# A change to a kernel

A Trainium2 kernel in Tile. Each change is traced through the code before it is run; then its result is given, and at the end why.

## The inputs

From the reference program:

~~~python
D_MODEL = 1024
BATCH = 1
SEQ = 128
DEPTH = 2
DEC_BATCH = 1
DEC_SEQ = 1024
PAST_LEN = 128
GRID_W = 64
N_HEADS = 8
N_KV_HEADS = 2
HEAD_DIM = 64
ATTN_WIDTH = N_HEADS * HEAD_DIM
KV_WIDTH = N_KV_HEADS * HEAD_DIM
CONV_WIDTH = D_MODEL // 4
CONV_GROUPS = 4
CONV_KSIZE = 31
HYENA_WIDTH = D_MODEL // 4
HYENA_ORDER = 2
HYENA_SHORT = 3
HYENA_POS_BANDS = 16
HYENA_POS_DIM = 1 + 2 * HYENA_POS_BANDS
HYENA_FILTER_HIDDEN = 64
HYENA_MIN_DECAY = math.log(1e-2) / 1.5
HYENA_MAX_DECAY = math.log(1e-2) / 0.3
MIX_WIDTH = ATTN_WIDTH + CONV_WIDTH + HYENA_WIDTH
IN_WIDTH = ATTN_WIDTH + 2 * KV_WIDTH + 2 * CONV_WIDTH + (HYENA_ORDER + 1) * HYENA_WIDTH
IN_SPLITS = (ATTN_WIDTH, ATTN_WIDTH + KV_WIDTH, ATTN_WIDTH + 2 * KV_WIDTH,
             ATTN_WIDTH + 2 * KV_WIDTH + 2 * CONV_WIDTH)
FFN_DIM = 2816
FFN_KSIZE = 3
ROPE_BASE = 10000.0
NORM_EPS = 1e-6
Q_BLOCK = 128
kernel_name = "hybrid_conv_gqa_hyena_prefix_dit_step"
~~~

The reference program's inputs, by name, type and shape:

~~~text
x_prompt: float32 [1, 128, 1024]
x_sample: float32 [1, 1024, 1024]
cache_k: float32 [1, 2, 128, 2, 64]
cache_v: float32 [1, 2, 128, 2, 64]
c: float32 [1, 1024]
c_ctx: float32 [1024]
norm1: float32 [2, 1024]
norm2: float32 [2, 1024]
w_mod: float32 [2, 1024, 6144]
b_mod: float32 [2, 6144]
w_in: float32 [2, 1024, 2048]
q_norm: float32 [2, 64]
k_norm: float32 [2, 64]
conv_dw_w: float32 [2, 31, 256]
conv_dw_b: float32 [2, 256]
conv_gn_w: float32 [2, 256]
conv_gn_b: float32 [2, 256]
conv_pw_w: float32 [2, 256, 256]
conv_pw_b: float32 [2, 256]
hy_short_w: float32 [2, 3, 768]
hy_short_b: float32 [2, 768]
hy_f_w1: float32 [2, 33, 64]
hy_f_b1: float32 [2, 64]
hy_f_w2: float32 [2, 64, 64]
hy_f_b2: float32 [2, 64]
hy_f_w3: float32 [2, 64, 1024]
hy_f_b3: float32 [2, 1024]
hy_freq: float32 [2, 64]
hy_bias: float32 [2, 2, 256]
w_o: float32 [2, 1024, 1024]
ffn_w_up: float32 [2, 1024, 5632]
ffn_dw_w: float32 [2, 3, 5632]
ffn_dw_b: float32 [2, 5632]
ffn_w_down: float32 [2, 2816, 1024]
final_norm: float32 [1024]
~~~

## The kernel

This version passes the check below. Parts that the changes do not touch are left out, as marked.

~~~python
import math
from contextlib import ExitStack
import numpy as np
import concourse.bass as bass
import concourse.tile as tile
from concourse import mybir
F32 = mybir.dt.float32
F32R = mybir.dt.float32r
AF = mybir.ActivationFunctionType
ALU = mybir.AluOpType
AX = mybir.AxisListType
DM = 1024
NP = 128
L = 1024
NT = NP + L
DEPTH = 2
EPS = 1e-6
SQH = math.sqrt(0.5)
SEG = [(0, 384), (384, 768), (768, 1152)]
PARTS = {0: [(0, 0, 128), (1, 128, 384)], 1: [(1, 384, 768)], 2: [(1, 768, 1152)]}
V_N1, V_N2, V_BMOD, V_QN, V_KN, V_CW, V_CB, V_GW, V_GB, V_PB = 0, 8, 16, 64, 65, 66, 128, 130, 132, 134
V_SW, V_SB, V_FW, V_FB, V_FN, NV = 136, 154, 160, 292, 336, 344
RESIDUES = [0, 4, 2, 6, 1, 5, 3, 7]
PAIRS = [(0, 4), (2, 6), (1, 3), (5, 7)]
MIX = [6, 7, 4, 5, 0, 1, 2, 3]
def _split(a):
    a = np.asarray(a, np.float64)
    m, e = np.frexp(a)
    hi = np.ldexp(np.round(m * 4096.0) / 4096.0, e)
    lo = a - hi
    m, e = np.frexp(lo)
    lo = np.ldexp(np.round(m * 4096.0) / 4096.0, e)
    return hi.astype(np.float32), lo.astype(np.float32)
def _constants():
# ... lines 35 to 43 left out
    def pack(mats, pairs):
        out = []
        for pr in pairs:
            h = [_split(m) for r in pr for m in mats[r]]
            out.append(np.concatenate([x[0] for x in h] + [x[1] for x in h], axis=1))
        return np.stack(out)
# ... lines 50 to 54 left out
        o.append(np.concatenate([x[0] for x in h] + [x[1] for x in h], axis=1))
# ... lines 56 to 60 left out
    z, win = [], []
    delta = np.abs(np.linspace(math.log(1e-2) / 1.5, math.log(1e-2) / 0.3, 256, dtype=np.float32))
    for n in (NP, L):
        t = np.linspace(0.0, 1.0, n, dtype=np.float32)[:, None]
        w = np.float32(2.0 * math.pi) * np.arange(n, dtype=np.float32)[:, None] / np.float32(n)
        b = np.linspace(1e-4, 15, 16, dtype=np.float32)[None, :]
        z.append(np.concatenate([t, np.cos(b * w), np.sin(-b * w)], axis=-1).T)
        win.append(np.exp(-t * delta[None, :]))
    c["ztab"] = np.concatenate(z, axis=1).astype(np.float32)
    ws = win[1].reshape(128, 8, 256)
    c["win"] = np.concatenate([ws, win[0][:, None, :]], axis=1).astype(np.float32).reshape(128, 9 * 256)
    inv_f = np.float32(10000.0) ** (-np.arange(0, 32, 2, dtype=np.float32) / np.float32(32))
    t = np.arange(L)
    cs = np.zeros((128, 2, L), np.float32)
    for d in range(64):
        pos = (t // 64 if d < 32 else t % 64).astype(np.float32)
        ang = pos * inv_f[d % 16]
        cs[d, 0] = cs[d + 64, 0] = np.cos(ang)
# ... lines 79 to 81 left out
    m = np.zeros((128, 260), np.float32)
# ... lines 83 to 88 left out
    c["cst"] = m
    return c
P3_PRIO, P4_PRIO, FIN_PRIO = (75, 45), (170, 140), (170, 120, 0)
SEGF = [(0, 386, 0, 386), (386, 770, 386, 770), (770, 1154, 770, 1152)]
P2_TAPS, TAPS_PRIO = 6, 300
SIDE_TAPS = 10
ORDER = [([10, 11, 12, 13, 14, 15, 0, 4, 5, 1, 8, 6, 9, 7, 2, 3], 9), ([10, 11, 12, 13, 14, 15, 0, 4, 5, 1, 8, 6, 9, 7, 2, 3], 9)]
MX_LAG = 1
def MX_NOW(j, half):
    return j == 0 and half == 0
class Kern:
    def __init__(self, ctx, tc, ins, outs, dbg=None):
        self.tc, self.nc, self.i, self.o = tc, tc.nc, ins, outs
        self.dbg = dbg or {}
        self.one = ctx.enter_context(tc.tile_pool(name="one", bufs=1))
        self.wp = ctx.enter_context(tc.tile_pool(name="wp", bufs=2))
        self.sm = ctx.enter_context(tc.tile_pool(name="sm", bufs=2))
        self.dp = ctx.enter_context(tc.tile_pool(name="dp", bufs=1, space=bass.MemoryType.DRAM))
        self.pa = ctx.enter_context(tc.tile_pool(name="pa", bufs=1, space=bass.MemoryType.PSUM))
        self.n = 0
        self.kept = {}
        self.wl_eng = tc.nc.gpsimd
        self.norm_pool = (2, 5)
    def uid(self):
        self.n += 1
        return self.n
    def ring(self, ctx, name, m, t, side=None):
        r = {}
        if m:
            r["m"] = self.pool(ctx, name + "m", m, side)
        r["t"] = self.psum(ctx, name + "t", t, side)
        return r
    def psum(self, ctx, name, bufs, side=None):
        return ctx.enter_context(self.tc.tile_pool(name=name, bufs=bufs, space=bass.MemoryType.PSUM, side=side, reuse_waits="tile"))
    def use(self, r):
        self.r = r
    def stream(self, gen, r):
        while True:
            old, self.r = self.r, r
            try:
                x = next(gen, Kern)
            finally:
                self.r = old
            if x is Kern:
                return
            yield x
    def pool(self, ctx, name, bufs, side=None):
        return ctx.enter_context(self.tc.tile_pool(name=name, bufs=bufs, side=side, reuse_waits="tile"))
    def M(self, name, dt=F32):
        return self.r["m"].tile([128, 512], dt, tag="m", name=name)
    def T(self, name):
        return self.r["t"].tile([128, 512], F32, tag="t", name=name)
    def N(self, name, tag, bufs, dt=F32):
        return (self.rp if tag == "rp" else self.np).tile([128, 384], dt, tag=tag, name=name, bufs=bufs)
    def A(self, name):
        return self.pa.tile([128, 512], F32, tag="t", name=name)
    def small(self, shape, name, dt=F32, bufs=2):
        return self.sm.tile(shape, dt, tag=name, name=name, bufs=bufs)
    def dram(self, shape, name):
        return self.dp.tile(shape, F32, name=name, tag=name)
    def dump(self, name, ap, off=None):
        if name in self.dbg:
            d = self.dbg[name]
            self.nc.sync.dma_start(d if off is None else off(d), ap)
    def act(self, out, in_, f=AF.Identity, **k):
        return self.nc.scalar.activation(out, in_, f, **k)
    def tt(self, out, a, b, op, eng=None):
        return (eng or self.nc.vector).tensor_tensor(out, a, b, op=op)
    def add(self, out, a, b, eng=None):
        return self.tt(out, a, b, ALU.add, eng)
    def sub(self, out, a, b, eng=None):
        return self.tt(out, a, b, ALU.subtract, eng)
    def mul(self, out, a, b, eng=None):
        return self.tt(out, a, b, ALU.mult, eng)
    def stt(self, out, a, s, b, op0, op1, eng=None):
        return (eng or self.nc.vector).scalar_tensor_tensor(out, a, s, b, op0=op0, op1=op1)
    def hilo(self, hi, lo, src, hi_eng="act", lo_eng=None):
        if hi_eng == "act":
            self.nc.scalar.copy(hi, src)
        else:
            hi_eng.tensor_copy(hi, src)
        self.tt(lo, src, hi.bitcast(F32), ALU.subtract, lo_eng)
    def mm(self, out, l, r, start, stop):
        self.nc.tensor.matmul(out, l, r, start=start, stop=stop)
    def mm3(self, out, lh, ll, rh, rl, start, stop):
        self.mm(out, lh, rh, start, False)
        self.mm(out, lh, rl, False, False)
        self.mm(out, ll, rh, False, stop)
    def tr(self, out, in_):
        n = in_.shape[0]
        self.nc.tensor.transpose(out, in_, self.ident[:n, :n])
    def const(self, out, name, k):
        if (name, k) in self.kept:
            self.nc.sync.dma_start(out.bitcast(F32), self.kept[name, k][:])
        else:
            self.nc.gpsimd.dma_start(out, self.i[name][k])
            d = self.kept[name, k] = self.dram(list(out.shape), f"{name}{k}r")
            self.nc.sync.dma_start(d[:], out.bitcast(F32))
    def wload(self, src):
        nc = self.nc
        raw = self.wp.tile([128, 512], F32, tag="wr", name="wraw", bufs=2)
        wh = self.wp.tile([128, 512], F32R, tag="wh", name="whi", bufs=4)
        wl = self.wp.tile([128, 512], F32R, tag="wl", name="wlo", bufs=4)
        nc.sync.dma_start(raw[:], src)
        self.hilo(wh[:], wl[:], raw[:], lo_eng=self.wl_eng)
        return wh, wl
    def wqueue(self, srcs, ahead=2, prio=0):
        q, got, pos = list(srcs), [], [0]
        def get(more=ahead):
            k = pos[0]
            pos[0] += 1
            while len(got) < min(len(q), k + 1 + more):
                with self.tc.high_priority(offset=prio):
                    got.append(self.wload(q[len(got)]))
            w, got[k] = got[k], None
            return w
        return get
    def dense(self, w, xh, xl, name, by_seg=False, order=range(8), segs=SEG, tick=None):
        ts = [self.T(name) for _ in segs]
        def part(h, wh, wl, t, a, b):
            for k in range(4):
                n = 4 * h + k
                c = order[n]
                self.mm3(t[:, : b - a], wh[:, 128 * k : 128 * k + 128], wl[:, 128 * k : 128 * k + 128],
                         xh[c][:, a:b], xl[c][:, a:b], n == 0, n == 7)
# ... lines 214 to 218 left out
        else:
            for h in range(2):
                wp = w()
                for n, (t, (a, b)) in enumerate(zip(ts, segs)):
                    part(h, *wp, t, a, b)
                    if tick is not None:
                        tick(3 * h + n)
        return ts
    def setup(self):
        nc, i = self.nc, self.i
        cst = self.one.tile([128, 260], F32, name="cst")
        nc.sync.dma_start(cst[:], i["cst"])
        self.ident, self.blk, self.sel, self.inv1k = cst[:, :128], cst[:, 128:256], cst[:, 256:258], cst[:, 258:260]
        self.eps = self.one.tile([128, 2], F32, name="eps")
        nc.vector.memset(self.eps[:, 0:1], EPS)
        nc.vector.memset(self.eps[:, 1:2], 64 * EPS)
        cd = self.one.tile([128, 16], F32, name="cd")
        nc.sync.dma_start(cd[:], i["cond"])
        self.vec = []
        for l in range(DEPTH):
            v = self.one.tile([128, NV], F32, name=f"vec{l}")
            nc.sync.dma_start(v[:], i["vec"][l])
            self.vec.append(v)
        self.modT = [self.one.tile([128, 2, 48], F32, name=f"mod{l}") for l in range(DEPTH)]
        self.aff = [self.one.tile([128, 2, 2, 8], F32, name=f"aff{l}") for l in range(DEPTH)]
        self.cwh = [self.one.tile([128, 62], F32, name=f"cwh{l}") for l in range(DEPTH)]
        self.cws = [self.one.tile([128, 30], F32, name=f"cws{l}") for l in range(DEPTH)]
        self.gnh = [self.one.tile([128, 4], F32, name=f"gnh{l}") for l in range(DEPTH)]
        for l in range(DEPTH):
            nc.vector.tensor_scalar(self.cwh[l][:], self.vec[l][:, V_CW : V_CW + 62], 0.5, None, op0=ALU.mult)
            h = self.cwh[l][:].rearrange("p (c k) -> p c k", c=2)
            self.add(self.cws[l][:].rearrange("p (c k) -> p c k", c=2), h[:, :, 0:30:2], h[:, :, 1:31:2])
            nc.vector.tensor_scalar(self.gnh[l][:], self.vec[l][:, V_GW : V_GW + 4], 0.5, None, op0=ALU.mult)
        self.cpad = self.one.tile([128, 8, 32], F32, name="cpad")
        nc.gpsimd.memset(self.cpad[:], 0.0)
        self.act(self.cpad[:, :, 0:2], cd[:].rearrange("p (a b) -> p a b", a=8), AF.Silu)
        self.hidD = self.dram([128, NT], "hidD")
        self.khD = [self.dram([2, 4, 128, 1024], f"khD{l}") for l in range(DEPTH)]
        self.khP = [self.dram([2, 128, 512], f"khP{l}") for l in range(DEPTH)]
        self.xD = self.dram([128, 8, NT], "xD")
        self.g1D = self.dram([5, 128, 512], "g1D")
        self.g2D = self.dram([2, 128, 1153], "g2D")
        self.mixD = [self.dram([2, 8, 128, NT], f"mixD{l}") for l in range(DEPTH)]
        self.qD = self.dram([4, 2, 128, L], "qD")
        self.kD = self.dram([2, 128, NT], "kD")
        self.vD = self.dram([128, 8, 2, 64], "vD")
        self.qpD = self.dram([4, 128, 128], "qpD")
        self.kpD = self.dram([128, 128], "kpD")
        self.vpD = self.dram([128, 128], "vpD")
        self.uD = self.dram([2, 128, NT], "uD")
        self.cD = self.dram([2, 128, NT], "cD")
    def mod(self, l, b, wm, n):
        nc, m = self.nc, None
        for k0 in range(0, 8, n):
            ws = []
            for k in range(k0, k0 + n):
                w = wm.tile([128, 2048], F32, tag="wm", name="wmod")
# ... lines 276 to 282 left out
            if m is None:
                m = wm.tile([128, 512], F32, tag="modm", name="modm", bufs=1)
# ... lines 285 to 301 left out
        yield
    def rms_acc(self, acc, c, x, seg, eng=None):
        a, b = seg
        self.rms_add(acc[:, a:b], x[:, a:b], c == 0, eng)
    def rms_add(self, acc, x, first, eng):
        if first:
            self.act(acc, x, AF.Square)
        else:
            m = self.M("sq")[:, : x.shape[-1]]
            self.act(m, x, AF.Square)
            self.add(acc, acc, m, eng)
    def rms_of(self, acc, seg):
        nc = self.nc
        a, b = seg
        t = self.A("rms")
        for j in range(3):
            self.mm(t[:, 2 * j : 2 * j + 2], acc[:, a + 128 * j : a + 128 * j + 128], self.inv1k, True, True)
        sd = self.small([128, 3], "sd")
        self.act(sd[:], t[:, 0:6].rearrange("p (a b) -> p a b", b=2)[:, :, 0], AF.Sqrt, bias=self.eps[:, 0:1])
        rr = self.small([128, 3], "rr")
        nc.vector.reciprocal(rr[:], sd[:])
        return rr
    def rms_rows(self, rr):
        R = self.A("rmsb")
        for j in range(3):
            self.mm(R[:, 128 * j : 128 * j + 128], rr[:, j : j + 1].to_broadcast([128, 128]), self.ident, True, True)
        m = self.N("rms", "nsq", 3)
        self.nc.scalar.copy(m[:], R[:, :384])
        return m
    def norm_seg(self, l, which, x, rr, hh, hl, s):
        nc, sh, g = self.nc, 0 if which == 0 else 24, self.nc.gpsimd
        a, b = SEG[s]
        R = self.rms_rows(rr)
        for c in range(8):
            y, xc = self.N("nt", "nw", 4), x(c, a, b)
            hi, lo = hh[c][:, a:b], hl[c][:, a:b]
            AB = [(u - a, v - a, self.aff[l][:, which, cond, c : c + 1], self.modT[l][:, cond, sh + c : sh + c + 1]) for cond, u, v in PARTS[s]]
# ... lines 339 to 348 left out
    def normed_dense2(self, l, which, x, hh, hl, w, name, prio):
        ws = [[w(0), w(0)] for _ in range(2)]
        def part(h, n, t, s):
            a, b = SEG[s]
            for k in range(4):
                for n_, t_ in zip(n, t):
                    wh, wl = ws[n_][h]
                    self.mm3(t_[:, : b - a], wh[:, 128 * k : 128 * k + 128], wl[:, 128 * k : 128 * k + 128],
                             hh[4 * h + k][:, a:b], hl[4 * h + k][:, a:b], h + k == 0, h == 1 and k == 3)
        def norm(s, rr):
            self.norm_seg(l, which, x, rr, hh, hl, s)
        with self.tc.high_priority(offset=prio[0]):
# ... lines 361 to 363 left out
        rr = self.rms_of(self.acc, SEG[1])
# ... lines 365 to 367 left out
        rr = self.rms_of(self.acc, SEG[2])
# ... lines 369 to 383 left out
    def sums64(self, xs, t=None, n0=0):
        t = self.A("s64") if t is None else t
        n = n0
        for x in xs:
            for j in range(0, x.shape[-1], 128):
                self.mm(t[:, 2 * n : 2 * n + 2], x[:, j : j + 128], self.sel, True, True)
                n += 1
        return t[:, : 2 * n].rearrange("p (n e) -> p n e", e=2)
    def bcast64(self, r, n0, n1, name):
        R = self.A(name)
        for j in range(n0, n1):
            for u in range(2):
                self.mm(R[64 * u : 64 * u + 64, 128 * (j - n0) : 128 * (j - n0) + 128],
                        r[:, j, u : u + 1].to_broadcast([128, 64]), self.ident, True, True)
        return R
    def sin(self, y, n):
        nc = self.nc
        MAG = 12582912.0
        c1 = 6.28125
        c2 = float(np.ldexp(np.round(np.ldexp(2 * math.pi - c1, 20)), -20))
        c3 = 2 * math.pi - c1 - c2
        nc.vector.tensor_scalar(n, y, 1.0 / (2 * math.pi), MAG, op0=ALU.mult, op1=ALU.add)
        nc.vector.tensor_scalar(n, n, MAG, None, op0=ALU.subtract)
        for c in (c1, c2, c3):
            self.stt(y, n, -c, y, ALU.mult, ALU.add)
        pi = 3.1415925
        nc.vector.tensor_scalar(y, y, pi, -pi, op0=ALU.min, op1=ALU.max)
        self.act(y, y, AF.Sin)
    def filter_mlp(self, fp):
        nc, i = self.nc, self.i
        z, n = fp.tile([128, NT], F32, tag="z", name="z"), fp.tile([128, 384], F32, tag="sn", name="sn")
        y = [fp.tile([128, NT], F32, tag="y0", name="y0"), z]
        hw = fp.tile([128, 259], F32, tag="hw", name="hw")
# ... lines 417 to 430 left out
    def filt_taps(self, l, o, r):
# ... lines 432 to 434 left out
        else:
            w = f.p.tile([128, 256], F32, tag="win", name="win", bufs=2)[:]
# ... lines 437 to 448 left out
        x = f.p.tile([128, 1024], F32R, tag="fe", name="eos", bufs=2)
        self.hilo(x[:, 0:512], x[:, 512:1024], eo[:])
        return x
    def filt_mat(self, p, r, bufs, keep=True):
        t = p.tile([128, 768], F32R, tag="fm", name="fmt", bufs=bufs)
        if keep:
            self.const(t[:], "dfte", r)
        else:
            self.nc.gpsimd.dma_start(t[:], self.i["dfte"][r])
        return t
    def filt(self, l, fp, eng=None, mats=None):
        nc = self.nc
        class f:
            p = fp
            hid = fp.tile([65, NT], F32, tag="fhid", name="fhid", bufs=1)
# ... lines 464 to 471 left out
        for o in range(2):
            f.w3[o] = fp.tile([65, 512], F32, tag="fw3", name="fw3", bufs=1)
# ... lines 474 to 477 left out
            f.hb[o] = fp.tile([1, 256], F32, tag="fhb", name="fhb", bufs=1)
# ... lines 479 to 482 left out
    def filt_one(self, l, o, eng):
        nc, f = self.nc, self.f
        xs = {}
        def two(name):
            t = f.p.tile([128, 1024], F32, tag="fb", name=name, bufs=7)
            return t[:, 0:512], t[:, 512:1024]
        def comp(r, c):
            x, mt = xs[r]
            t = self.T("fc")
            for half in range(2):
                m = c + half
                self.mm3(t[:, 256 * half : 256 * half + 256], mt[:, 128 * m : 128 * m + 128], mt[:, 384 + 128 * m : 512 + 128 * m],
                         x[:, 256 * half : 256 * half + 256], x[:, 512 + 256 * half : 768 + 256 * half], True, True)
            return t
        def load(r):
            xs[r] = (self.filt_taps(l, o, r), f.mats[r] if o == 0 and f.mats else self.filt_mat(f.p, r, 3 - l))
        def ahead(r):
            n = RESIDUES.index(r) + 1
            if n < 8:
                load(RESIDUES[n])
# ... lines 503 to 540 left out
        A, B = self.M("fA")[:], self.M("fB")[:]
        C, D = d1i, d3r
# ... lines 543 to 549 left out
        def v(x):
            return x.rearrange("p (c x) -> p c x", c=2)
        for n, (E, X, sc) in enumerate(((E0, O0, 1.0), (E2, O2, 1.0))):
            t = f.p.tile([128, 1024], F32, tag="fb", name="fK", bufs=7)
# ... lines 554 to 558 left out
        for n, sc in ((2, SQH), (3, -SQH)):
            t = f.p.tile([128, 1024], F32, tag="fb", name="fK", bufs=7)
# ... lines 561 to 566 left out
    def filt_prompt(self, l, o, eng=None):
        nc, f = self.nc, self.f
        x = self.filt_taps(l, o, 8)
        F = f.p.tile([128, 768], F32R, tag="fm", name="fmt", bufs=3 - l)
# ... lines 571 to 573 left out
        for half in range(2):
# ... lines 575 to 580 left out
    def H(self, name, dt=F32):
        return self.hy.tile([128, 1024], dt, tag="h", name=name)
    def short(self, l, m, ts):
        nc, v = self.nc, self.vec[l]
        raw = self.hs.tile([128, 1156], F32, tag="raw", name="raw", bufs=1)
# ... lines 586 to 592 left out
        z = self.hs.tile([128, 1156], F32, tag="zs", name="zs", bufs=3)
# ... lines 594 to 599 left out
    def to_tokens(self, zz, ra, rb):
        t = self.T("tok")
        for u, r in enumerate((ra, rb)):
            for c in range(2):
                self.tr(t[:, 256 * u + 128 * c : 256 * u + 128 * c + 128], zz[c][:, 129 + r : 1153 : 8])
        return t
    def to_tokens_p(self, zz):
        t = self.T("tokp")
        for c in range(2):
            self.tr(t[:, 128 * c : 128 * c + 128], zz[c][:, 0:128])
        return t
    def hy_v(self, zz):
        self.u = {}
        for q in (0, 2, 1, 3):
            t = self.to_tokens(zz, q, q + 4)
            x = self.H("u", F32R)
            self.hilo(x[:, 0:512], x[:, 512:1024], t[:])
            for n, r in enumerate((q, q + 4)):
                self.u[r] = (x[:, 256 * n : 256 * n + 256], x[:, 512 + 256 * n : 768 + 256 * n])
        t = self.to_tokens_p(zz)
        self.up = self.hq.tile([128, 512], F32R, tag="up", name="up", bufs=1)
        self.hilo(self.up[:, 0:256], self.up[:, 256:512], t[:, 0:256])
    def hy_g1(self, zz):
        nc = self.nc
        t = self.to_tokens_p(zz)
        g = self.M("g1")
        nc.scalar.copy(g[:, :256], t[:, :256])
        nc.sync.dma_start(self.g1D[4, :, :256], g[:, :256])
        for n, (ra, rb) in enumerate(PAIRS):
            t = self.to_tokens(zz, ra, rb)
            g = self.M("g1")
            nc.scalar.copy(g[:], t[:])
            nc.sync.dma_start(self.g1D[n], g[:])
            yield
    def load_g1(self, n):
        g = self.hq.tile([128, 512], F32, tag="g1", name="g1l", bufs=1)
        w = 512 if n < 4 else 256
        self.nc.sync.dma_start(g[:, :w], self.g1D[n, :, :w])
        return g[:, :w]
    def hy_prompt(self, l, o):
        nc = self.nc
        FG = self.hq.tile([128, 1024], F32R, tag="fm", name="pmat", bufs=2)
        for n in range(2):
            self.const(FG[:, 512 * n : 512 * n + 512], "dftp", n)
        F, G = FG[:, 0:512], FG[:, 512:1024]
        X = self.T("xp")
# ... lines 646 to 648 left out
        K = self.hq.tile([128, 1024], F32, tag="kh", name="khatp", bufs=2)
# ... lines 650 to 652 left out
        def v(x):
            return x.rearrange("p (c x) -> p c x", c=2)
        K = v(K[:, :512])
# ... lines 656 to 667 left out
    def hy_conv(self, l, o, mid):
        nc = self.nc
        eng = nc.gpsimd
        def v2(x):
            return x.rearrange("p (c x) -> p c x", c=2)
        def sw(x):
            return v2(x)[:, ::-1, :]
        def v4(t):
            return t[:].rearrange("p (n x) -> p n x", n=4)
        def two(name):
            t = self.H(name)
            return t[:, 0:512], t[:, 512:1024]
        def part(F, n, r):
            t = self.T("ft")
            uh, ul = self.u[r]
            for c in range(2):
                j = 128 * (2 * n + c)
                self.mm3(t[:, 256 * c : 256 * c + 256], F[:, j : j + 128], F[:, 512 + j : 640 + j], uh, ul, True, True)
            return t
        def sd(q):
            F = self.hq.tile([128, 1024], F32R, tag="fm", name="fmat", bufs=2)
            self.const(F[:], "dftf", q)
            a = part(F, 0, q)
            m = self.M("ta")
            nc.scalar.copy(m[:], a[:])
            b = part(F, 1, q + 4)
            s, d = two("sd")
            self.add(s, m[:], b[:])
            self.sub(d, m[:], b[:])
            return s, d
# ... lines 698 to 714 left out
        A, C, B, D = (t[:, 256 * k : 256 * k + 256] for k in range(4))
# ... lines 716 to 719 left out
        J, K_ = two("jk")
# ... lines 721 to 725 left out
        Y = []
        for n in range(4):
            X = self.H("X")
# ... lines 729 to 739 left out
            K = self.hq.tile([128, 1024], F32, tag="kh", name="khat", bufs=2)
            nc.sync.dma_start(K[:], self.khD[l][o, n])
            def kb(c):
                return K[:, 512 * c : 512 * c + 512].unsqueeze(1).to_broadcast([128, 2, 512])
# ... lines 744 to 769 left out
        V, W = two("vw")
# ... lines 771 to 785 left out
        for n in range(4):
            Z = self.H("Z")
# ... lines 788 to 800 left out
            F = self.hq.tile([128, 1024], F32R, tag="fm", name="imat", bufs=2)
# ... lines 802 to 809 left out
    def hyena(self, l, za, zb):
# ... lines 811 to 813 left out
        def mid0():
            t = self.hy_prompt(l, 0)
            m = self.M("u2p")
            self.mul(m[:, 0:256], t[:, 0:256], self.load_g1(4))
            self.up = self.hq.tile([128, 512], F32R, tag="up", name="up", bufs=1)
            self.hilo(self.up[:, 0:256], self.up[:, 256:512], m[:, 0:256])
# ... lines 820 to 833 left out
        def mid1():
            for c in range(2):
                g = self.hs.tile([128, 1156], F32, tag="zs", name="g2", bufs=3)
                nc.sync.dma_start(g[:, :1153], self.g2D[c])
                g2.append(g)
                out.append(self.hs.tile([128, NT], F32, tag="zs" if c else "raw", name="hyo", bufs=3 if c else 1))
# ... lines 840 to 861 left out
        yield
    def mix_out(self, l, c, x, a, b):
        nc = self.nc
        for p in range(0, b - a, 512):
            n = min(512, b - a - p)
            h, lo = self.M("mh", F32R), self.M("ml", F32R)
            self.hilo(h[:, :n], lo[:, :n], x[:, p : p + n])
            nc.sync.dma_start(self.mixD[l][0, c, :, a + p : a + p + n], h[:, :n].bitcast(F32))
            nc.sync.dma_start(self.mixD[l][1, c, :, a + p : a + p + n], lo[:, :n].bitcast(F32))
        self.dump(f"mix{l}", x, lambda d: d[:, c, a:b])
# ... lines 872 to 884 left out
    def normed(self, l, ts, w, scale, eps, done, dst):
# ... lines 886 to 898 left out
        for s in range(3):
            R = self.bcast64(sd, 3 * s, 3 * s + 3, "nr")
# ... lines 901 to 905 left out
    def do_q(self, l, j, ts):
        return self.normed(l, ts, self.vec[l][:, V_QN : V_QN + 1], 1.0, self.eps[:, 1:2],
                           lambda x: self.nc.sync.dma_start(self.qpD[j], x), lambda p, a, b: self.qD[j, p, :, a:b])
    def do_k(self, l, ts):
        nc = self.nc
        def done(x):
            nc.sync.dma_start(self.kpD[:], x)
            nc.sync.dma_start(self.o["nk"][l], x)
        yield from self.normed(l, ts, self.vec[l][:, V_KN : V_KN + 1], 1.0 / 64, self.eps[:, 0:1], done, lambda p, a, b: self.kD[p, :, a:b])
        m, hi, lo = self.N("ck", "rp", 4), self.N("ckh", "rp", 4, F32R), self.N("ckl", "rp", 4, F32R)
        nc.sync.dma_start(m[:, :128], self.i["ckT"][l])
        self.hilo(hi[:, :128], lo[:, :128], m[:, :128])
        nc.sync.dma_start(self.kD[0, :, L:NT], hi[:, :128].bitcast(F32))
        nc.sync.dma_start(self.kD[1, :, L:NT], lo[:, :128].bitcast(F32))
# ... lines 920 to 943 left out
    def do_gate(self, ts):
        ms = []
        for t in ts:
            m = self.N("th", "nw", 4)
            self.act(m[:], t[:, :384], AF.Tanh, scale=0.5)
            ms.append(m)
        return ms
    def do_glu(self, l, c, th, ta):
        for s, (a, b) in enumerate(SEG):
            self.stt(th[s][:], th[s][:], 1.0, ta[s][:, :384], ALU.add, ALU.mult)
            self.nc.sync.dma_start(self.uD[c, :, a:b], th[s][:])
    def open_short(self):
        self.hctx = ExitStack()
        self.hs = self.pool(self.hctx, f"hs{self.uid()}", 1, "right")
    def phase1(self, l, x, pre):
        nc = self.nc
        with ExitStack() as ctx:
            with self.tc.high_priority(offset=P4_PRIO[0] + 40):
                self.np = self.pool(ctx, f"np{l}", 1)
                hp = self.pool(ctx, f"h{l}", 8)
                hh = [hp.tile([128, NT], F32R, tag="hh", name="hh") for _ in range(8)]
                hl = [hp.tile([128, NT], F32R, tag="hl", name="hl") for _ in range(8)]
# ... lines 966 to 974 left out
            def tick(n):
                next(post, None)
                if n % 3 < 2 and bg is not None:
                    next(bg, None)
            for k, m in enumerate(order):
# ... lines 980 to 985 left out
                if m == 11:
# ... lines 987 to 991 left out
                    self.cs = cp.tile([128, 2 * L], F32, tag="cs", name="cs")
# ... lines 993 to 1034 left out
    def open_attention(self, l):
        nc = self.nc
        self.actx = ctx = ExitStack()
        self.sp = self.psum(ctx, f"S{l}", 1, "right")
        kp = self.pool(ctx, f"kv{l}", 1, "right")
        self.K1, self.K2 = [], []
        for g in range(2):
            r = slice(64 * g, 64 * g + 64)
            t = kp.tile([128, NT], F32R, tag=f"ka{g}", name="k1")
            nc.gpsimd.dma_start(t[0:64, :].bitcast(F32), self.kD[0, r, :])
            nc.gpsimd.dma_start(t[64:128, :].bitcast(F32), self.kD[1, r, :])
            self.K1.append(t)
            t = kp.tile([66, NT], F32R, tag=f"kb{g}", name="k2")
            nc.gpsimd.memset(t[64:66, :].bitcast(F32), 1.0)
            nc.gpsimd.dma_start(t[0:64, :].bitcast(F32), self.kD[0, r, :])
            self.K2.append(t)
        self.qp = kp
        self.cp = self.pool(ctx, f"cv{l}", 1, "right")
    def phase2(self, l, mods):
        nc = self.nc
        with ExitStack() as ctx:
            tp = self.pool(ctx, f"tp{l}", 1)
            self.ap = self.pool(ctx, f"at{l}", 1)
            kp = self.pool(ctx, f"v{l}", 1)
            main = {"m": self.pool(ctx, f"g{l}", 5), "t": self.pa}
            side = {"m": self.pool(ctx, f"gc{l}", 3), "t": self.pa}
            self.use(main)
            wm = self.pool(ctx, f"wm{l}", 3)
            self.sq = self.psum(ctx, f"s{l}", 1)
            V = self.V = kp.tile([128, 18, 65], F32, tag="v", name="vt")
            nc.gpsimd.memset(V[:, :, 64:65], 1.0)
            nc.sync.dma_start(V[:, 0:16, 0:64], self.vD[:].rearrange("p a b e -> p (a b) e"))
            nc.sync.dma_start(V[:, 16:18, 0:64], self.i["cv"][l].rearrange("p (b e) -> p b e", b=2))
            bgs = [self.stream(self.prompt_attention(l, kp), side), self.stream(self.tapped_conv(l, tp, self.cp), side)]
            if mods is not None:
                bgs.append(self.stream(mods(wm), side))
# ... lines 1071 to 1075 left out
    def prompt_attention(self, l, kp):
        nc = self.nc
        KP = []
        for g in range(2):
            t = kp.tile([128, 128], F32, tag=f"kp{g}", name="kpt")
            for u in range(2):
                nc.sync.dma_start(t[64 * u : 64 * u + 64, :], self.kpD[64 * g : 64 * g + 64, :])
            KP.append(t)
        VP = kp.tile([128, 128], F32, tag="vp", name="vpt")
        nc.sync.dma_start(VP[:], self.vpD[:])
        for j in range(4):
            g = j // 2
            qp, P = self.M("qp"), self.M("pp")
            nc.sync.dma_start(qp[:, :128], self.qpD[j])
            rs = self.small([128, 2], "prs")
            for hd in range(2):
                r = slice(64 * hd, 64 * hd + 64)
                t = self.T("sp")
                self.mm(t[:, :128], qp[r, :128], KP[g][r, :], True, True)
                nb = self.small([128, 1], "pnb")
                nc.vector.tensor_reduce(nb[:], t[:, :128], op=ALU.max, axis=AX.X)
                nc.vector.tensor_scalar(nb[:], nb[:], -1.0, None, op0=ALU.mult)
                self.act(P[:, 128 * hd : 128 * hd + 128], t[:, :128], AF.Exp, bias=nb[:], accum_out=rs[:, hd : hd + 1])
            nc.vector.reciprocal(rs[:], rs[:])
            yield
            for hd in range(2):
                p = P[:, 128 * hd : 128 * hd + 128]
                nc.vector.tensor_scalar(p, p, rs[:, hd : hd + 1], None, op0=ALU.mult)
            t = self.T("ppt")
            for hd in range(2):
                self.tr(t[:, 128 * hd : 128 * hd + 128], P[:, 128 * hd : 128 * hd + 128])
            m = self.M("ppm")
            nc.scalar.copy(m[:, :256], t[:, :256])
            t = self.T("avp")
            for hd in range(2):
                self.mm(t[64 * hd : 64 * hd + 64, :128], VP[:, 64 * g : 64 * g + 64], m[:, 128 * hd : 128 * hd + 128], True, True)
            if self.dbg:
                x = self.M("dbg")
                nc.scalar.copy(x[:, :128], t[:, :128])
                t = x
            self.mix_out(l, j, t[:, :128], 0, 128)
            yield
    def maxes(self, j):
        nc, g, Q = self.nc, j // 2, []
        for u in range(2):
            r = slice(64 * u, 64 * u + 64)
            a = self.qp.tile([128, L], F32R, tag="q1", name="q1", bufs=4)
            b = self.qp.tile([66, L], F32R, tag="q2", name="q2", bufs=4)
# ... lines 1124 to 1129 left out
        def put(b, half, n):
            t = self.sp.tile([128, 512], F32, tag="S", name="mxt", bufs=3)
            for k in range(4):
                self.tr(t[0:2, 128 * k : 128 * k + 128], n[:, k, :].bitcast(F32))
            nc.scalar.copy(b[64:66, 512 * half : 512 * half + 512], t[0:2, :])
        for half in range(2):
            for a, b in Q:
                m3 = self.small([128, 4, 3], "mx3")
                for k in range(4):
                    i = 512 * half + 128 * k
                    for s in range(3):
                        S = self.sp.tile([128, 512], F32, tag="S", name="S", bufs=3)
                        self.mm(S[:, :384], a[:, i : i + 128], self.K1[g][:, 384 * s : 384 * s + 384], True, True)
                        nc.vector.tensor_reduce(m3[:, k, s : s + 1], S[:, :384], op=ALU.max, axis=AX.X)
                    if k == MX_LAG and tail:
                        put(*tail)
                        tail = None
                    if k == 3:
                        mx, n = self.small([128, 4], "mx"), self.small([128, 4, 2], "nmx", F32R)
                        nc.vector.tensor_reduce(mx[:], m3[:], op=ALU.max, axis=AX.X)
                        nc.vector.tensor_scalar(n[:, :, 0], mx[:], -1.0, None, op0=ALU.mult)
                        self.stt(n[:, :, 1], mx[:], -1.0, n[:, :, 0].bitcast(F32), ALU.mult, ALU.subtract)
                        tail = b, half, n
                        if MX_NOW(j, half):
                            put(*tail)
                            tail = None
# ... lines 1156 to 1159 left out
    def attention(self, l, bgs):
        nc, ap, K1, K2, V = self.nc, self.ap, self.K1, self.K2, self.V
        pend, acc, fins = [], {}, []
        def drain(n):
            while len(pend) > n:
                j, half, c, P = pend.pop(0)
                g = j // 2
                if c == 0:
                    acc[0] = [self.sq.tile([128, 512], F32, tag=f"av{u}", name="av") for u in range(2)]
                for u in range(2):
                    for k in range(4):
                        self.mm(acc[0][u][:, 65 * k : 65 * k + 65], P[:, 512 * u + 128 * k : 512 * u + 128 * k + 128], V[:, 2 * c + g, :],
                                c == 0 and k == 0, c == 8 and k == 3)
                if c == 8:
                    fins.append(self.finish(l, j, half, acc[0]))
        Q = self.first
        for j in range(4):
            g = j // 2
            cur, mg, nxt = Q, self.maxes(j + 1) if j < 3 else iter(()), None
            for half in range(2):
                for c in range(9):
                    S = self.sq.tile([128, 2, 512], F32, tag="st", name="st")
                    for k, (K, n) in enumerate(((K1[g], 128), (K2[g], 66))):
                        for u in range(2):
                            self.mm(S[:, u, :], K[:n, 128 * c : 128 * c + 128], cur[u][k][:n, 512 * half : 512 * half + 512], k == 0, k == 1)
                    P = ap.tile([128, 1024], F32, tag="p", name="p", bufs=4)
                    self.act(P[:], S[:].rearrange("p a b -> p (a b)"), AF.Exp)
                    nxt = next(mg, nxt)
                    pend.append((j, half, c, P))
                    drain(2)
                    for f in fins:
                        next(f, None)
                    for b in bgs:
                        for _ in range(3 if 9 * half + c + 18 * j > 40 else 1):
                            next(b, None)
            Q = nxt
            for Q in mg:
                pass
        drain(0)
        for f in fins:
            for _ in f:
                pass
    def finish(self, l, j, half, av):
        nc = self.nc
        O, rr = self.M("av"), self.small([128, 2, 4, 1], "rs")
        o = O[:].rearrange("p (k u e) -> p u k e", k=4, u=2)
        for u in range(2):
            a = av[u][:, 0:260].rearrange("p (k e) -> p k e", e=65)
            nc.vector.reciprocal(rr[:, u], a[:, :, 64:65])
            self.mul(o[:, u], a[:, :, 0:64], rr[:, u].to_broadcast([128, 4, 64]))
        yield
        t = self.T("avt")
        for k in range(4):
            self.tr(t[:, 128 * k : 128 * k + 128], O[:, 128 * k : 128 * k + 128])
        self.mix_out(l, j, t[:], 128 + 512 * half, 640 + 512 * half)
        yield
    def taps(self, l, tp):
        nc, v, w = self.nc, self.vec[l], self.cwh[l]
        n = 584
        for c in range(2):
            U = tp.tile([128, 1198], F32, tag="cu", name="cu", bufs=1)
            for p, q in ((0, 15), (143, 158), (1182, 1198)):
                nc.gpsimd.memset(U[:, p:q], 0.0)
            nc.sync.dma_start(U[:, 15:143], self.uD[c, :, 0:128])
            nc.sync.dma_start(U[:, 158:1182], self.uD[c, :, 128:NT])
            e, d = U[:].rearrange("p (m u) -> p u m", u=2)[:, 0, :], U[:].rearrange("p (m u) -> p u m", u=2)[:, 1, :]
            D = tp.tile([128, 598], F32, tag="cd2", name="cd2", bufs=1)
            O = tp.tile([128, 1168], F32, tag="ca", name="ca", bufs=1)
            y0, y1 = O[:].rearrange("p (m u) -> p u m", u=2)[:, 0, :], O[:].rearrange("p (m u) -> p u m", u=2)[:, 1, :]
            h = w[:, 31 * c : 31 * c + 31]
            def low():
                return self.tc.high_priority(offset=-TAPS_PRIO)
            with low():
                self.sub(D[:], e[:, 1:599], d[:, 0:598])
                self.sub(e[:, 0:599], e[:, 0:599], d[:, 0:599])
            yield
            Z = None
            for k in range(16 - SIDE_TAPS, 16):
                y = tp.tile([128, n], F32, tag="cz" if Z is None else "cy", name="cz", bufs=1 if Z is None else 2)
                self.act(y[:], e[:, k : k + n], AF.Copy, scale=h[:, 2 * k : 2 * k + 1])
                if Z is None:
                    Z = y
                else:
                    self.add(Z[:], Z[:], y[:], nc.gpsimd)
            for k in range(16):
                with low():
                    s = h[:, 30:31] if k == 15 else self.cws[l][:, 15 * c + k : 15 * c + k + 1]
                    if k == 0:
                        nc.vector.tensor_scalar(y0, d[:, 0:n], s, v[:, V_CB + c : V_CB + c + 1], op0=ALU.mult, op1=ALU.add)
                    else:
                        self.stt(y0, d[:, k : k + n], s, y0, ALU.mult, ALU.add)
                yield
            for k in range(15):
                with low():
                    self.stt(y1, D[:, k : k + n], h[:, 2 * k + 1 : 2 * k + 2], y1 if k else y0, ALU.mult, ALU.add)
                yield
            for k in range(16 - SIDE_TAPS):
                with low():
                    self.stt(y0, e[:, k : k + n], h[:, 2 * k : 2 * k + 1], y0, ALU.mult, ALU.add)
                yield
            if Z is not None:
                self.add(y0, y0, Z[:])
            nc.sync.dma_start(self.cD[c, :, 0:128], O[:, 0:128])
            nc.sync.dma_start(self.cD[c, :, 128:NT], O[:, 143:1167])
        yield
    def tapped_conv(self, l, tp, cp):
        for n, _ in enumerate(self.taps(l, tp)):
            if n % P2_TAPS == 0:
                yield
        yield from self.conv(l, cp)
    def conv(self, l, cp):
        nc, v, h = self.nc, self.vec[l], self.gnh[l]
        def tile(name, tag, bufs=2, dt=F32):
            return cp.tile([128, 384], dt, tag=tag, name=name, bufs=bufs)
# ... lines 1274 to 1292 left out
        for s, (a, b) in enumerate(SEG):
            xs = []
            for c in range(2):
                d, q, n = ds[2 * s + c], tile("csq", "csq"), 6 * s + 3 * c
                R = self.bcast64(sd, n, n + 3, "cr")
# ... lines 1298 to 1313 left out
    def phase3(self, l, bgf):
# ... lines 1315 to 1317 left out
        x = self.x = [xp.tile([128, NT], F32, tag=f"x{c}", name="xt") for c in range(8)]
        self.acc = xp.tile([128, NT], F32, tag="acc", name="acc")
        with ExitStack() as ctx:
# ... lines 1321 to 1323 left out
            for c in (3, 6, 7, 4, 5, 0, 1, 2):
                mp = self.pool(ctx, f"mix{l}{c}", 1, "right")
                mh[c], ml[c] = (mp.tile([128, NT], F32R, tag=t, name=t) for t in ("mh", "ml"))
# ... lines 1327 to 1346 left out
    def free_x(self):
        self.xs.close()
    def phase4(self, l):
        nc, v, x = self.nc, self.vec[l], self.x
        with ExitStack() as ctx:
            with self.tc.high_priority(offset=P3_PRIO[0] + 40):
                self.np = self.pool(ctx, f"np4{l}", 1)
                hp = self.pool(ctx, f"f{l}", 8)
                hh = [hp.tile([128, NT], F32R, tag="hh", name="hh") for _ in range(8)]
                hl = [hp.tile([128, NT], F32R, tag="hl", name="hl") for _ in range(8)]
# ... lines 1357 to 1359 left out
            pd = [fp.tile([128, 1156], F32, tag=f"pd{k}", name="pd") for k in range(2)]
# ... lines 1361 to 1375 left out
            for kind, c in order:
                if kind == "u":
                    last, us = c == 21, []
                    g = [fp.tile([128, 1154], F32R, tag=t, name=t, bufs=3) for t in ("gh", "gl")]
                    for n, m in enumerate((c + 22, c)):
                        u = fp.tile([128, 1154], F32, tag="u", name="fu", bufs=3)
# ... lines 1382 to 1402 left out
    def up_in(self, p, ts, segs):
        for t, (a, b) in zip(ts, segs):
            for u, v, o in ((a, min(b, 128), 1), (max(a, 128), b, 2)):
                if u < v:
                    self.nc.scalar.copy(p[:, u + o : v + o], t[:, u - a : v - a])
    def up_out(self, l, m, n, p, us, a, b, g):
        v, f = self.vec[l], V_FW + 3 * m
        u = us[n][:, a:b]
        self.act(u, p[:, a + 1 : b + 1], AF.Identity, scale=v[:, f + 1 : f + 2], bias=v[:, V_FB + m : V_FB + m + 1])
        self.stt(u, p[:, a:b], v[:, f : f + 1], u, ALU.mult, ALU.add)
        self.stt(u, p[:, a + 2 : b + 2], v[:, f + 2 : f + 3], u, ALU.mult, ALU.add)
        if n == 0:
            self.act(u, u, AF.Silu)
        else:
            y = us[0][:, a:b]
            self.mul(y, y, u)
            self.hilo(g[0][:, a:b], g[1][:, a:b], y)
    def down(self, l, w, k, segs, gg, last):
        x = self.x
        for mm in range(2):
# ... lines 1423 to 1439 left out
    def final(self):
        v = self.vec[0]
        with ExitStack() as ctx:
            with self.tc.high_priority(offset=FIN_PRIO[0] + 40):
                self.np = self.pool(ctx, "npf", 1)
            for s, (a, b) in enumerate(SEG):
                with self.tc.high_priority(offset=FIN_PRIO[s]):
                    rr = self.rms_of(self.acc, (a, b))
                with self.tc.high_priority(offset=FIN_PRIO[s] - 30 if s < 2 else 0):
                    R = self.rms_rows(rr)
# ... lines 1450 to 1459 left out
    def run(self):
        nc = self.nc
        self.setup()
        def x0(c, a, b):
            m = self.N("x0", "rp", 4)
            nc.sync.dma_start(m[:, : b - a], self.i["xT"][:, c, a:b])
            return m[:, : b - a]
# ... lines 1467 to 1470 left out
        self.acc = fp.tile([128, NT], F32, tag="acc", name="acc")
        with ExitStack() as ctx:
# ... lines 1473 to 1476 left out
            mats["win"] = dp.tile([128, 9 * 256], F32, tag="win", name="wins")
# ... lines 1478 to 1482 left out
            def sums(c, segs):
                for a, b in segs:
                    t = xr.tile([128, 384], F32, tag="x", name="xr")
                    nc.sync.dma_start(t[:], self.i["xT"][:, c, a:b])
                    self.rms_add(self.acc[:, a:b], t[:], c == 0, nc.gpsimd)
# ... lines 1488 to 1496 left out
        def mods0(wm):
            for l, b in ((0, 1), (0, 2), (1, 0)):
                yield from self.mod(l, b, wm, 2)
        def mods1(wm):
            for b in (1, 2):
                yield from self.mod(1, b, wm, 2)
# ... lines 1503 to 1514 left out
    def cols(v):
        return v.reshape(-1, 128).T
# ... lines 1517 to 1537 left out
    def pieces(w, m):
        return w.reshape(DEPTH, 2, 4, 128, m, 128).transpose(0, 4, 1, 3, 2, 5).reshape(DEPTH, m, 2, 128, 512)
# ... lines 1540 to 1557 left out
_OUTS = {"y": (128, 8, NT), "nk": (DEPTH, 128, 128), "nv": (DEPTH, 128, 128)}
def _unpack(r):
    y = r["y"].transpose(2, 1, 0).reshape(NT, DM)
    nk = r["nk"].reshape(DEPTH, 2, 64, 128).transpose(0, 3, 1, 2)[None]
    nv = r["nv"].reshape(DEPTH, 2, 64, 128).transpose(0, 3, 1, 2)[None]
    f = np.ascontiguousarray
    return f(y[None, :NP]), f(y[None, NP:]), f(nk), f(nv)
def build(tc, ins, outs, dbg=None):
    with ExitStack() as ctx:
        Kern(ctx, tc, ins, outs, dbg).run()
def kernel(**inputs):
    import concourse.bacc as _bacc
    import concourse.tile as _tile
    from concourse.bass_utils import run_bass_kernel_spmd as _run
    arrays = {f"in_{k}": v for k, v in _pack(inputs).items()}
    nc = _bacc.Bacc("TRN2", target_bir_lowering=False, num_devices=1)
    ins = {k[3:]: nc.dram_tensor(k, v.shape, F32, kind="ExternalInput").ap() for k, v in arrays.items()}
    outs = {k: nc.dram_tensor(f"out_{k}", s, F32, kind="ExternalOutput").ap() for k, s in _OUTS.items()}
    with _tile.TileContext(nc, schedule_with_timeline_sim=True) as tc:
        build(tc, ins, outs)
    r = _run(nc, [arrays], core_ids=[0])
    return _unpack({k: r.results[0][f"out_{k}"] for k in _OUTS})
~~~

## The check

Each version is built for the chip and then run in the instruction-level simulator with its race detector on. The run must end, and the outputs must be finite and agree with the reference within bounds. A version can fail by a data race, a semaphore race, a deadlock, NaN or inf, wrong values, a read of memory that it has not written, or a refusal by the build. The simulator fills memory that was never written with NaN and refuses most reads of bytes that still belong to an earlier tile. Tile gives a tile its slot at its first write; tiles of one tag take their slots in the order in which the code first writes them, while other ready work may be reordered; a deadlock over slots is found when the kernel is built.

## Change 1, to the kernel above

~~~diff
--- before.py
+++ after.py
@@ -79,13 +79,15 @@
         s = np.sin(ang)
         cs[d, 1] = cs[d + 64, 1] = -s if d % 32 < 16 else s
     c["rope"] = cs.reshape(128, 2 * L)
-    m = np.zeros((128, 260), np.float32)
+    m = np.zeros((128, 262), np.float32)
     m[:, :128] = np.eye(128)
     m[:64, 128:192] = 1.0 / 64
     m[64:, 192:256] = 1.0 / 64
     m[:64, 256] = 1.0
     m[64:, 257] = 1.0
     m[:, 258:260] = 1.0 / DM
+    m[0:128:64, 260] = 1.0
+    m[32:128:64, 261] = 1.0
     c["cst"] = m
     return c
 P3_PRIO, P4_PRIO, FIN_PRIO = (75, 45), (170, 140), (170, 120, 0)
@@ -226,9 +228,12 @@
         return ts
     def setup(self):
         nc, i = self.nc, self.i
-        cst = self.one.tile([128, 260], F32, name="cst")
+        cst = self.one.tile([128, 262], F32, name="cst")
         nc.sync.dma_start(cst[:], i["cst"])
         self.ident, self.blk, self.sel, self.inv1k = cst[:, :128], cst[:, 128:256], cst[:, 256:258], cst[:, 258:260]
+        self.sel4 = cst[:, 260:262]
+        self.ones = self.one.tile([128, 32], F32, name="ones")
+        nc.gpsimd.memset(self.ones[:], 1.0)
         self.eps = self.one.tile([128, 2], F32, name="eps")
         nc.vector.memset(self.eps[:, 0:1], EPS)
         nc.vector.memset(self.eps[:, 1:2], 64 * EPS)
@@ -1061,10 +1066,9 @@
             self.use(main)
             wm = self.pool(ctx, f"wm{l}", 3)
             self.sq = self.psum(ctx, f"s{l}", 1)
-            V = self.V = kp.tile([128, 18, 65], F32, tag="v", name="vt")
-            nc.gpsimd.memset(V[:, :, 64:65], 1.0)
-            nc.sync.dma_start(V[:, 0:16, 0:64], self.vD[:].rearrange("p a b e -> p (a b) e"))
-            nc.sync.dma_start(V[:, 16:18, 0:64], self.i["cv"][l].rearrange("p (b e) -> p b e", b=2))
+            V = self.V = kp.tile([128, 18, 64], F32, tag="v", name="vt")
+            nc.sync.dma_start(V[:, 0:16, :], self.vD[:].rearrange("p a b e -> p (a b) e"))
+            nc.sync.dma_start(V[:, 16:18, :], self.i["cv"][l].rearrange("p (b e) -> p b e", b=2))
             bgs = [self.stream(self.prompt_attention(l, kp), side), self.stream(self.tapped_conv(l, tp, self.cp), side)]
             if mods is not None:
                 bgs.append(self.stream(mods(wm), side))
@@ -1165,13 +1169,19 @@
                 j, half, c, P = pend.pop(0)
                 g = j // 2
                 if c == 0:
-                    acc[0] = [self.sq.tile([128, 512], F32, tag=f"av{u}", name="av") for u in range(2)]
+                    acc[0] = [self.sq.tile([128, 512], F32, tag=f"av{u}", name=n) for u, n in enumerate(("av", "avs"))]
+                o, sm = acc[0]
                 for u in range(2):
-                    for k in range(4):
-                        self.mm(acc[0][u][:, 65 * k : 65 * k + 65], P[:, 512 * u + 128 * k : 512 * u + 128 * k + 128], V[:, 2 * c + g, :],
-                                c == 0 and k == 0, c == 8 and k == 3)
+                    self.mm(o[64 * u : 64 * u + 64, :], V[:, 2 * c + g, :], P[:, 512 * u : 512 * u + 512], c == 0, c == 8)
+                if c % 2 == 0 and c < 8:
+                    acc[1] = P
+                else:
+                    for k, x in enumerate((acc[1], P) if c < 8 else (P,)):
+                        for u in range(2):
+                            r = 64 * k + 32 * u
+                            self.mm(sm[r : r + 32, :], self.ones[:], x[:, 512 * u : 512 * u + 512], c == 1, c == (7 if k else 8))
                 if c == 8:
-                    fins.append(self.finish(l, j, half, acc[0]))
+                    fins.append(self.finish(l, j, half, acc[0], j == 3 and half == 1))
         Q = self.first
         for j in range(4):
             g = j // 2
@@ -1182,7 +1192,7 @@
                     for k, (K, n) in enumerate(((K1[g], 128), (K2[g], 66))):
                         for u in range(2):
                             self.mm(S[:, u, :], K[:n, 128 * c : 128 * c + 128], cur[u][k][:n, 512 * half : 512 * half + 512], k == 0, k == 1)
-                    P = ap.tile([128, 1024], F32, tag="p", name="p", bufs=4)
+                    P = ap.tile([128, 1024], F32, tag="p", name="p", bufs=5)
                     self.act(P[:], S[:].rearrange("p a b -> p (a b)"), AF.Exp)
                     nxt = next(mg, nxt)
                     pend.append((j, half, c, P))
@@ -1199,19 +1209,36 @@
         for f in fins:
             for _ in f:
                 pass
-    def finish(self, l, j, half, av):
-        nc = self.nc
-        O, rr = self.M("av"), self.small([128, 2, 4, 1], "rs")
-        o = O[:].rearrange("p (k u e) -> p u k e", k=4, u=2)
-        for u in range(2):
-            a = av[u][:, 0:260].rearrange("p (k e) -> p k e", e=65)
-            nc.vector.reciprocal(rr[:, u], a[:, :, 64:65])
-            self.mul(o[:, u], a[:, :, 0:64], rr[:, u].to_broadcast([128, 4, 64]))
-        yield
-        t = self.T("avt")
-        for k in range(4):
-            self.tr(t[:, 128 * k : 128 * k + 128], O[:, 128 * k : 128 * k + 128])
-        self.mix_out(l, j, t[:], 128 + 512 * half, 640 + 512 * half)
+    def finish(self, l, j, half, av, last):
+        nc = self.nc
+        O, S = self.M("av"), self.M("sums")
+        nc.scalar.copy(O[:], av[0][:])
+        nc.scalar.copy(S[:], av[1][:])
+        if last:
+            t = self.T("rs")
+            for k in range(4):
+                self.mm(t[:, 2 * k : 2 * k + 2], S[:, 128 * k : 128 * k + 128], self.sel4, True, True)
+            rr = self.small([128, 4, 2], "rs")
+            nc.vector.reciprocal(rr[:], t[:, 0:8].rearrange("p (k u) -> p k u", u=2))
+            R = self.bcast64(rr, 0, 4, "orr")
+        else:
+            d, e = self.dram([2, 2, 512], f"sums{l}{j}{half}"), self.dram([2, 512], f"sumr{l}{j}{half}")
+            nc.sync.dma_start(d[:].rearrange("a u x -> (a u) x"), S[0:128:32, :])
+            n = self.small([128, 2, 8], "ns")
+            for a in range(2):
+                nc.sync.dma_start(n[:, a], d[a].rearrange("u (p e) -> (u p) e", e=8))
+            yield
+            yield
+            self.add(n[:, 0], n[:, 0], n[:, 1])
+            nc.vector.reciprocal(n[:, 0], n[:, 0])
+            nc.sync.dma_start(e[:].rearrange("u (p e) -> (u p) e", e=8), n[:, 0])
+            R = self.M("orr")
+            for u in range(2):
+                nc.sync.dma_start(R[64 * u : 64 * u + 64, :], e[u : u + 1, :].to_broadcast([64, 512]))
+            yield
+            yield
+        self.mul(O[:], O[:], R[:])
+        self.mix_out(l, j, O, 128 + 512 * half, 640 + 512 * half)
         yield
     def taps(self, l, tp):
         nc, v, w = self.nc, self.vec[l], self.cwh[l]
~~~

### Trace

1. Hunks in order.
- `_constants`: `m` grows to 262 columns. Column 260 is 1 at rows 0 and 64, column 261 at rows 32 and 96.
- `setup`: `cst` is [128, 262]. New names are `self.sel4` and `self.ones` ([128, 32], memset on GpSimd).
- `phase2`: `V` becomes [128, 18, 64]. Its ones column and memset are gone.
- `drain`: `av0` holds transposed outputs and `av1` holds sums; `acc[1]` keeps a `P`; `finish` gets a flag.
- `attention`: tag `p` goes from 4 to 5 buffers.
- `finish`: copies to SBUF, then reciprocals either through DRAM tiles or (last) through the PE, then a multiply and `mix_out`.

2. Constants. `m[0:128:64, 260]` names rows 0 and 64, and `m[32:128:64, 261]` names rows 32 and 96. The older slices end at 260, so `ident`, `blk`, `sel` and `inv1k` keep their columns. The input's shape is taken from the array by `v.shape`, and the tile is 262 wide. Part of `_constants` and `_pack` is left out, but the printed assignment `c["cst"] = m` follows the new rows.

3. Output matmul. `self.mm(o[64 * u : 64 * u + 64, :], V[:, 2 * c + g, :], P[:, 512 * u : 512 * u + 512], ...)`: lhsT is [128, 64], rhs is [128, 512] and out is [64, 512] fp32, exactly one bank. Index 2c+g runs 0..17, as before. The result at (64u+e, q) is the sum over keys of V[key, e]·P[key, q]. K is 128 on both sides and the dtype is F32 on both. Are all V bytes written? The two DMAs cover 0:16 and 16:18 over all 64 columns, so yes.

4. Do the two open groups in `av0` clear each other's bits? For u=0 the quadrants are 0 and 1; for u=1 they are 2 and 3. The Trainium skill's PSUM page limits a `first_mm` clear to the bank × the quadrants written, and calls groups in different quadrants independent. At c=0 each half starts, c=1..7 accumulate, and c=8 stops. No quadrant is shared.

5. Sum matmuls, by hand.
- c=0: `acc[1] = P0`, no matmul.
- c=1: the list is (P0, P1). k=0 writes rows 0 and 32, k=1 writes rows 64 and 96, each of 32 rows, all with start True (`c == 1`).
- c=2: hold P2. c=3: P2 goes to rows 0 and 32, P3 to rows 64 and 96, with start False.
- c=7: P6 and P7; stop is `c == 7` for k=1 and false for k=0.
- c=8: `c % 2 == 0 and c < 8` is false, so the else branch takes `(P,)`. k=0 adds P8 to rows 0 and 32, start False, stop True.
Each quadrant gets one start, and its rows then add. Rows 0 and 64 together count nine chunks of head 0, rows 32 and 96 nine chunks of head 1. Every one of 128 rows is written before the copy. Each output occupies one full quadrant, so the per-quadrant bit setting reaches no other group. The tiles use full K, so no two different row tiles meet in a bank. Output starts of 0, 32, 64 and 96 are the tensor engine page's column tile positions.

6. Does holding `acc[1]` exhaust tag `p`? When P(n) is first written, pending are n-1 and n-2, and possibly n-3 is held: four live with the new one, against five slots. P(n) reuses P(n-5); its last reader is emitted when n-4 is drained, at iteration n-2. That precedes P(n) in the code. At a half's edge, c=8 does not use the held tile and c=0 replaces it. No slot cycle.

7. Are the single `av0`/`av1` slots freed in time? Chunk 8 is popped at c=1 of the next half, and the same trip runs `next(f, None)`, which emits both ScalarE copies. The next half's c=0 is popped at c=2, so its tiles are first written after those copies in code order. For j=3 half=1, `drain(0)` pops 7 and 8, then the closing loop runs the generator. `finish` received the list object itself, so later assignment to `acc[0]` does not change it.

8. Ring `m` of `main` has 5 slots. One non-final `finish` takes O, S, R, mh and ml: five. S ends at its DMA, O and R end at the multiply and `mix_out`. The next `finish` begins 9 trips later, the final one after 7 more trips; this one ends at its sixth step, so its accesses are all emitted. The background streams use `side`. The final one takes O, S, mh and ml. Nothing waits for a later tile.

9. DRAM path. `S[0:128:32, :]` yields rows 0, 32, 64, 96, which as (a u) are a=0 u=0, a=0 u=1, a=1 u=0, a=1 u=1. The partition step is in dim 0, which is where the DMA page takes partitions from. Then `d[a].rearrange("u (p e) -> (u p) e", e=8)` has p=64; strides 512 and 8 merge since 64·8 = 512, giving [128, 8]. Both `n[:, 0]` and `n[:, 1]` are filled before the add. The sum and reciprocal are [128, 8] in SBUF, in one quadrant start. `e` takes the same layout back. `R` rows 64u..64u+63 read `e[u : u + 1, :]`, repeated; only the source repeats. Is DMA after DMA on one queue ordered? Not by the queue itself, but `d` and `e` are pool tiles, whose write-read dependencies Tile turns into waits. Tags contain l, j and half, all unique.

10. Final path. `self.mm(t[:, 2 * k : 2 * k + 2], S[:, 128 * k : ...], self.sel4, True, True)` gives t[q, u] = S[32u, q] + S[64+32u, q]. `rr` is [128, 4, 2], fully written. `bcast64(rr, 0, 4, "orr")` fills all 512 columns of both halves, with R[64u.., 128j+q] = rr[q, j, u]. `T("rs")` and `A("orr")` share the one slot of `pa`; the last read of `t` is the reciprocal, before R's first write. The multiply has O in SBUF and R in PSUM, one PSUM input only.

11. Layout into `mix_out`. Formerly the transposed tile held row 64u+e and column 128k+q. O now holds row 64u+e and column 512-wide query index, the same. `x[:, p : p + n]` works on the tile, n=512. The `dump` call would only matter with `dbg`.

12. `self.ones` is memset in `setup` before any use, in a legal memory for GpSimd. PSUM bank counts are unchanged: S 3, st 2, av0/av1 2, pa 1, for 8. SBUF grows by about 4.2 KiB in phase 2 (one `P`, less 72 bytes of V, plus small tiles). The `cv` pool and part of phase 2 are left out, so the total cannot be formed.

13. Weighing. No fault was met. The riskiest new access is the interleaved accumulation in `av1`, closed by `r = 64 * k + 32 * u` with start only at `c == 1`. What remains is the unseen space total and the builder's acceptance of the row-96 outputs and the stepped DMA source. The forecast is that the version passes.

Verdict before the run: it passes the check (chance of passing: 83 in 100).

### Result

The version passed the check.

## Why change 1 passed

A near version produced NaN or inf:

~~~text
NonfiniteError: mixD0_109 has 65536 nan elements, 44.44444444444444%
~~~

From that version to this one:

~~~diff
--- before.py
+++ after.py
@@ -1177,8 +1177,8 @@
                     acc[1] = P
                 else:
-                    for n, x in enumerate((acc[1], P) if c < 8 else (P,)):
+                    for k, x in enumerate((acc[1], P) if c < 8 else (P,)):
                         for u in range(2):
-                            r = 64 * n + 32 * u
-                            self.mm(sm[r : r + 32, :], self.ones[:], x[:, 512 * u : 512 * u + 512], c == 1, c == 8 if n == 0 else c == 7)
+                            r = 64 * k + 32 * u
+                            self.mm(sm[r : r + 32, :], self.ones[:], x[:, 512 * u : 512 * u + 512], c == 1, c == (7 if k else 8))
                 if c == 8:
                     fins.append(self.finish(l, j, half, acc[0], j == 3 and half == 1))
~~~

The easiest place to break is `def drain(n):` with `while len(pend) > n:`, because the change adds a loop inside that `while`. In the passing version the loop binds `k` and `x`, so `n` stays the bound. After the last trip `pend` holds chunks 7 and 8 of j=3, half=1. `drain(0)` pops both, and chunk 8 reaches `fins.append(self.finish(...))`.

The near version wrote `for n, x in enumerate(...)`. Popping chunk 7 in `drain(0)` leaves n=1, and one entry remains, so `1 > 1` is false. Chunk 8 is never drained and the last `finish` is never created. Its `mix_out` should fill columns 640 to 1151 of `mixD[l]`, c=3.

That fits the message: 512 columns × 128 rows = 65536 elements, and 65536 / (128 × 1152) = 44.44 %. These bytes are never written, and the simulator fills such memory with NaN. That the reported array is the c=3 piece is likely, not printed. Earlier halves do get finished, since their leftover chunks are popped in the next half. The deciding rule is Python scoping, from the code; the unwritten-NaN rule is the simulator's.

The sums also hold: one start per quadrant at `c == 1`, as the PSUM page's zero-region rule needs.

On a chip. No chip run of this version is shown, and a pass in the simulator leaves that open.

The trace in hindsight. The forecast was right. Steps 5 and 7 decided it: nine chunks per head are summed, and `drain(0)` pops 7 and 8. Step 7 took the bound for granted and never asked whether the added loop rebinds `n`, the fault of the near version. The counts recompute: four live `P` tiles against five slots, eight PSUM banks, about 4.2 KiB growth. The result settles the doubts of step 13: space suffices, and the builder takes the row-96 outputs and the stepped DMA source. Step 12 formed no space total because it depends on left-out lines; part of step 2 rested on left-out lines too.

To carry over. When a loop is added inside a function whose outer `while` tests a parameter, check that no new loop variable rebinds it, and run the final flush call by hand to see that the last item is popped.
